# A change to a kernel

A Trainium2 kernel in Tile. Each change is traced through the code before it is run; then its result is given, and at the end why.

## The inputs

From the reference program:

~~~python
D_MODEL = 1024
BATCH = 1
SEQ = 512
DEPTH = 1
RET_HEADS = 4
RET_DV = D_MODEL // RET_HEADS
RET_DK = RET_DV // 2
RET_CHUNK = 128
SC_WIDTH = D_MODEL
CONV_WIDTH = 3
NSA_DH = 64
NSA_HEADS = D_MODEL // NSA_DH
NSA_KV_HEADS = 4
NSA_HPG = NSA_HEADS // NSA_KV_HEADS
CMP_BLOCK = 32
CMP_STRIDE = 16
CMP_HIDDEN = 256
SLC_BLOCK = 64
N_SELECT = 16
WINDOW = 512
Q_CHUNK = 64
D_FF = ((8 * D_MODEL // 3 + 127) // 128) * 128
N_BRANCH = 3
EPS = 1e-6
NEG = -1e30
FORCE = 1e6
RET_QK_W = RET_HEADS * RET_DK
RET_V_W = RET_HEADS * RET_DV
NSA_Q_W = NSA_HEADS * NSA_DH
NSA_KV_W = NSA_KV_HEADS * NSA_DH
IN_SPLITS = (RET_QK_W, RET_QK_W, RET_V_W, RET_V_W, SC_WIDTH, SC_WIDTH, SC_WIDTH,
             NSA_Q_W, 6 * NSA_KV_W, 3 * NSA_HEADS, N_BRANCH * D_MODEL)
IN_WIDTH = sum(IN_SPLITS)
IN_OFFSETS = tuple(np.cumsum(IN_SPLITS)[:-1].tolist())
DN_HEADS = 4
DN_HEAD_DIM = 128
DN_WIDTH = DN_HEADS * DN_HEAD_DIM
DN_QKV_WIDTH = 3 * DN_WIDTH
DN_CONV = 4
DN_CHUNK = 64
SWA_HEADS = 8
def setup_inputs(seed=0):
    out = dict(first_inputs(seed))
    for name, value in second_inputs(seed + 1).items():
        if name != "x":
            out[name + "_2"] = value
    return out
def setup_inputs(seed=0):
    import zlib
    import numpy as np
    out = dict(_drawn_inputs(seed))
    spreads = {}
    factors = {'ret_norm_w': 8.0,
     'nsa_cmp_pos': 8.0,
     'ffn_norm_w': 3.63,
     'attn_norm_2': 4.7,
     'dn_out_norm_2': 7.789,
     'swa_q_norm_2': 8.0,
     'swa_k_norm_2': 8.0,
     'swa_sinks_2': 64.0,
     'rel_bias_2': 21.542,
     'ffn_norm_2': 14.244}
    for name, (base, spread) in spreads.items():
        noise = np.random.default_rng([zlib.crc32(name.encode()), seed]).standard_normal(out[name].shape)
        drawn = base * np.exp(spread * noise) if base else spread * noise
        out[name] = __import__('jax').numpy.asarray(drawn.astype(out[name].dtype))
    for name, factor in factors.items():
        out[name] = (out[name] * factor).astype(out[name].dtype)
    return out
~~~

## The kernel

This version passes the check below. Parts that the changes do not touch are left out, as marked.

~~~python
import math
from contextlib import ExitStack
import numpy as np
import concourse.bass as bass
import concourse.tile as tile
from concourse import mybir
F32 = mybir.dt.float32
F32R = mybir.dt.float32r
I32 = mybir.dt.int32
AF = mybir.ActivationFunctionType
OP = mybir.AluOpType
AX = mybir.AxisListType
T = 512
NT = 4
D = 1024
KD = 8
FF = 2816
NF = FF // 128
# ... lines 19 to 28 left out
V_KG = V_QG + 1
V_PK = V_KG + 1
V_PV = V_PK + 16
V_N = V_PV + 16
R_RET = 0
R_DNO = 1024
# ... lines 35 to 37 left out
R_N = R_DT + 4
def _f(a):
    return np.ascontiguousarray(a, dtype=np.float32)
def _tiles(w):
    k, n = w.shape
    return np.ascontiguousarray(w.reshape(k // 128, 128, n // 128, 128).transpose(2, 1, 0, 3))
# ... lines 44 to 77 left out
        same = (p[:, None] // (2 * b)) == (cols[None] // (2 * b))
# ... lines 79 to 104 left out
def nsa_head(j, s):
    p, i = divmod(j, 4)
    return 8 * p + 4 * s + i
def prep(i):
    i = {k: np.asarray(v) for k, v in i.items()}
    a = {}
    a["xT"] = np.ascontiguousarray(i["x"][0].T.reshape(KD, 128, T).transpose(1, 0, 2))
# ... lines 112 to 114 left out
    for n, k in (("rq", 512), ("rk", 512), ("rv", 1024), ("rg", 1024), ("sb", 1024), ("sc", 1024), ("sx", 1024),
                 ("nq", 1024), ("kc", 256), ("vc", 256), ("ks", 256), ("vs", 256), ("kw", 256), ("vw", 256),
# ... lines 117 to 119 left out
    perm = np.concatenate([np.arange(64) + 64 * nsa_head(j, s) for j in range(8) for s in range(2)])
    a["w_kcvc"] = _tiles(np.concatenate([o["kc"], o["vc"]], 1))
    a["w_kswk"] = _tiles(np.concatenate([o["ks"], o["kw"]], 1))
    a["w_nq"] = _tiles(o["nq"][:, perm])
    a["w_rqk"] = _tiles(np.concatenate([o["rq"], o["rk"]], 1))
    a["w_sc"] = np.ascontiguousarray(np.stack([_tiles(o["sc"]), _tiles(o["sx"]), _tiles(o["sb"])], 1))
    a["w_mg"] = _tiles(o["mg"])
    a["w_vs"] = _blocks(o["vs"], [256])[0]
    a["w_vw"] = _blocks(np.concatenate([o["vw"], o["ng"]], 1), [304])[0]
    a["w_rv"] = np.stack(_blocks(o["rv"], [256] * 4))
# ... lines 130 to 136 stand in the diff
    a["w_fd"] = _tiles(i["w_ffn_down"][0])
    a["cw1"] = np.ascontiguousarray(i["nsa_cmp_w1"][0].reshape(2, 16, 128, 256).transpose(0, 2, 1, 3))
    a["cw2"] = np.ascontiguousarray(i["nsa_cmp_w2"][0].reshape(2, 2, 128, 64).transpose(2, 0, 1, 3))
    a["cw2"] = np.concatenate([a["cw2"], a["cw2"]], 3)
    w = i["w_in_2"][0]
    qkv, z, ba, sq, sk, sv, gt = np.split(w, [1536, 2048, 2056, 2568, 2696, 2824], axis=1)
    a["x_qkv"] = _tiles(qkv)
    p2 = np.concatenate([np.arange(64) + 64 * h for j in range(4) for h in (j, 4 + j)])
    a["x_sqk"] = _tiles(np.concatenate([sq[:, p2], sk], 1))
    a["x_zb"] = np.stack(_blocks(np.concatenate([sv, ba, z], 1), [324, 324]))
    a["x_gt"] = _tiles(gt)
    a["x_bd"] = _tiles(i["w_branch_dn_2"][0])
    a["x_bs"] = _tiles(i["w_branch_swa_2"][0])
    a["x_wo"] = _tiles(i["w_out_2"][0])
    a["x_gu"] = np.ascontiguousarray(np.stack([_tiles(i["w_gate_2"][0]), _tiles(i["w_up_2"][0])], 1))
    a["x_dn"] = _tiles(i["w_down_2"][0])
    pos = i["nsa_cmp_pos"][0].reshape(2, 16, 128)
# ... lines 154 to 159 left out
    v += [pos[0].T, pos[1].T]
    a["vecs"] = np.ascontiguousarray(np.concatenate(v, 1))
    a["rows"] = np.concatenate([i["ret_norm_w"][0], i["dn_out_norm_2"][0], i["swa_sinks_2"][0], i["dn_a_log_2"][0],
# ... lines 163 to 165 left out
    for k, names in enumerate(C_SETS):
# ... lines 167 to 170 left out
class Kern:
    def __init__(self, tc, A, out, ctx, dbg=None):
        self.tc, self.nc, self.A, self.out, self.dbg = tc, tc.nc, A, out, dbg or {}
        P = lambda n, b, **k: ctx.enter_context(tc.tile_pool(name=n, bufs=b, **k))
        self.cp = P("consts", 1)
        self.up = P("units", 16)
        self.wp = P("weights", 2)
        self.sp = P("work", 2)
        self.pp = P("psum", 2, space=bass.MemoryType.PSUM)
        self.dp = P("scratch", 1, space=bass.MemoryType.DRAM)
        self.last = self.first = None
    def unit(self, dt=F32, shape=(128, 4, 512)):
        return self.up.tile(list(shape), dt, name="u")
    def units(self, n, dt=F32):
        ts = [self.unit(dt) for _ in range((n + 3) // 4)]
        return lambda k, c=slice(None): ts[k // 4][:, k % 4, c]
    def ps(self, kind, bufs):
        return self.pp.tile([128, 512], F32, name=kind, bufs=bufs)
    def psg(self):
        return self.ps("g", 2)
    def pss(self):
        return self.ps("s", 2)
    def pst(self):
        return self.ps("t", 2)
    def tmp(self, n=512, tag="w"):
        return self.sp.tile([128, 512], F32, name=tag, bufs={"w": 5, "st": 3, "sm": 2, "PT": 2}[tag])[:, :n]
    def small(self, name, n, bufs=2, dt=F32):
        return self.sp.tile([128, n], dt, name=name, bufs=bufs)
    def after(self, ins, dep):
        if dep is not None:
            self.tc.add_manual_dep(ins.ins, dep.ins.name,
                                   mybir.DependencyInfo(mybir.DependencyClass.NoSync, mybir.DependencyReason.DATA),
                                   reason="keeps its place")
        return ins
    def load(self, dst, src, dep=None):
        return self.after(self.nc.gpsimd.dma_start(dst, src), dep)
# ... lines 207 to 211 left out
    def const(self, n):
        s, o, k = C_OFF[n]
        return self.consts[s][:, o:o + k]
    def load_consts(self, s):
        t = self.cp.tile([128, C_LEN[s] if s == 0 else max(C_LEN[1:])], F32, name="c0" if s == 0 else "c1")
        self.load(t[:, :C_LEN[s]], self.A[f"consts{s}"], self.last)
        self.consts[s] = t
    def mm(self, out, l, r, start, stop):
        self.last = self.nc.tensor.matmul(out, l, r, start=start, stop=stop)
        return self.last
    def split(self, hi, lo, src, scale=None):
        nc = self.nc
        if scale is None:
            nc.scalar.activation(hi, src, AF.Copy)
            nc.vector.tensor_sub(lo, src, hi.bitcast(F32))
# ... lines 227 to 233 stand in the diff
        n = int(np.prod(ap.shape[1:]))
# ... lines 235 to 247 stand in the diff
            for k in range(n):
                s = slice(k * 128, (k + 1) * 128)
                q = k0 + k
                self.mm(p, wh[:, s], xh(q), q == 0, False)
                self.mm(p, wh[:, s], xl(q), False, False)
                self.mm(p, wl[:, s], xh(q), False, q == nk - 1)
        return p
    def gemm_nat(self, w, n, xh, xl, evac):
        step = 1024 // n
        ch = []
        for k0 in range(0, KD, step):
            m = min(step, KD - k0)
            ch.append((k0, m) + self.weight(w[:, k0:k0 + m, :]))
        for t in range(NT):
            p = self.psg()
            for k0, m, wh, wl in ch:
                for k in range(m):
                    s = slice(k * n, (k + 1) * n)
                    q = k0 + k
                    ts = slice(t * 128, (t + 1) * 128)
                    self.mm(p[:, :n], xh(q, ts), wh[:, s], q == 0, False)
                    self.mm(p[:, :n], xh(q, ts), wl[:, s], False, False)
                    self.mm(p[:, :n], xl(q, ts), wh[:, s], False, q == KD - 1)
            evac(t, p)
    def rsqrt(self, v, n, name="rs"):
        nc = self.nc
        y = self.small(name + "y", n, 1, dt=I32)
        nc.vector.tensor_scalar(y, v.bitcast(I32), 1, None, op0=OP.logical_shift_right)
        nc.vector.tensor_scalar(y, y, -1.0, 1597463007.0, op0=OP.mult, op1=OP.add)
        y = y.bitcast(F32)
        a = self.small(name + "a", n, 1)
        r = self.small(name + "r", n)
# ... lines 280 to 299 left out
    def row_bcast(self, r, name="R"):
        p = self.ps("o", 1)
        for t in range(NT):
            self.nc.tensor.transpose(p[:, t * 128:(t + 1) * 128], r[:, t:t + 1].to_broadcast([128, 128]), self.ident)
        R = self.cp.tile([128, 512], F32, name=name)
        self.nc.vector.tensor_copy(R, p)
        return R
    def square_add(self, acc, k, x, scale=None):
        nc = self.nc
        sq = acc[0] if k == 0 else self.tmp(tag="sm")
        if scale is None:
            nc.scalar.activation(sq, x, AF.Square)
        else:
            nc.scalar.activation(sq, x, AF.Square, scale=scale)
        if k == KD - 1:
            acc.append(sq)
        elif k:
            nc.vector.tensor_add(acc[0], acc[0], sq)
    def accum(self, name="acc"):
        return [self.cp.tile([128, 512], F32, name=name)]
    def finish_norm(self, acc):
        nc = self.nc
        r = self.rsqrt(self.mean_eps(self.colsum(acc)), 4)
        self.set_norm(r)
    def set_norm(self, r):
        nc = self.nc
        self.r = self.cp.tile([128, 4], F32, name="rkeep")
        self.rh = self.cp.tile([128, 4], F32, name="rhkeep")
        nc.vector.tensor_copy(self.r, r)
        nc.vector.tensor_scalar(self.rh, r, 0.5, None, op0=OP.mult)
        self.R = self.row_bcast(r)
    def scaled(self, p, out=None):
        t = self.tmp() if out is None else out
        self.nc.vector.tensor_mul(t, p, self.R)
        return t
    def setup(self):
        nc, A = self.nc, self.A
        self.vecs = self.cp.tile([128, V_N], F32, name="vecs")
        nc.scalar.dma_start(self.vecs, A["vecs"])
# ... lines 339 to 345 stand in the diff
        acc = self.accum()
        for k in range(KD):
            self.split(xh(k), xl(k), x(k), self.vec(NORM1 + k))
        self.xh, self.xl = xh, xl
        self.consts = {}
        self.load_consts(0)
        self.load_consts(1)
        self.rows = self.cp.tile([128, R_N - R_DNO], F32, name="rows")
        self.load(self.rows, A["rows"][:, R_DNO:R_N].to_broadcast([128, R_N - R_DNO]))
        self.ident = self.const("ident")
        for k in range(KD):
            self.square_add(acc, k, x(k))
        self.finish_norm(acc)
        self.first = first
    def conv(self, dst, src, w, nt, stride, j):
        nc = self.nc
        nc.scalar.activation(dst, src, AF.Copy, scale=self.vec(w + (nt - 1) * stride + j))
# ... lines 363 to 376 stand in the diff
        gl = self.sp.tile([128, 2, 128], F32, name="zz", bufs=3)
        for hh in range(2):
            p = self.ps("o", 1)
            for i in range(16):
                self.mm(p[:, :128], w1[i // 8][:, i % 8, hh * 128:(hh + 1) * 128], blk[:, i, :], i == 0, i == 15)
            x = self.tmp(128)
            nc.scalar.activation(x, p[:, :128], AF.Copy)
            y = self.tmp(128)
            nc.vector.tensor_mul(y, x, x)
            nc.vector.tensor_scalar(y, y, 0.044715, 1.0, op0=OP.mult, op1=OP.add)
            nc.vector.tensor_mul(y, y, x)
            nc.scalar.activation(y, y, AF.Tanh, scale=math.sqrt(2.0 / math.pi))
            nc.vector.scalar_tensor_tensor(y, y, 1.0, x, op0=OP.add, op1=OP.mult)
            nc.vector.tensor_scalar(gl[:, hh, :], y, 0.5, None, op0=OP.mult)
# ... lines 391 to 461 stand in the diff
        q = self.tmp()
        nc.vector.scalar_tensor_tensor(q, p, 0.125, self.R, op0=OP.mult, op1=OP.mult)
        st = [self.sp.tile([128, 512], F32R, name="st", bufs=3) for s in range(2)]
        for s in range(2):
            rows, oth = slice(64 * s, 64 * s + 64), slice(64 - 64 * s, 128 - 64 * s)
# ... lines 467 to 555 stand in the diff
        for k in range(nk):
            p = self.pst()
            for t in range(NT):
                nc.tensor.transpose(p[:, t * 128:(t + 1) * 128], src(t, slice(k * 128, (k + 1) * 128)), self.ident)
            self.split(yh(k), yl(k), p)
        return yh, yl
    def ret_proj(self):
        nc, A = self.nc, self.A
        rot = self.unit(shape=(128, 2, 512))
        self.load(rot, A["rot"].rearrange("p (a c) -> p a c", a=2), self.last)
        nc.vector.tensor_mul(rot, rot, self.R[:, None, :].to_broadcast([128, 2, 512]))
        q, k = self.units(4), self.units(4)
        for j in range(8):
            p = self.gemm(A["w_rqk"][j], self.xh, self.xl)
            dst = q(j) if j < 4 else k(j - 4)
            b = self.tmp()
            nc.vector.tensor_mul(dst, p, rot[:, 0, :])
            nc.vector.tensor_mul(b[0:64], p[64:128], rot[64:128, 1, :])
            nc.vector.tensor_mul(b[64:128], p[0:64], rot[0:64, 1, :])
            nc.gpsimd.tensor_add(dst, dst, b)
        rv = [self.unit(shape=(128, 2, 1024)) for _ in range(2)]
        for h in range(RH):
            def ev(t, p):
                nc.scalar.activation(rv[t // 2][:, t % 2, h * 256:(h + 1) * 256], p[:, :256], AF.Copy, scale=self.r[:, t:t + 1])
            self.gemm_nat(A["w_rv"][h], 256, self.xh, self.xl, ev)
        self.rq, self.rk, self.rv = q, k, rv
    def ret_attn(self):
        nc, A = self.nc, self.A
        w = self.unit(shape=(128, 1024))
        self.load(w, A["rows"][:, R_RET:R_RET + 1024].to_broadcast([128, 1024]), self.last)
        nc.vector.tensor_scalar(w, w, 0.5, None, op0=OP.mult)
        self.ry = [self.unit(shape=(128, 2, 1024)) for _ in range(2)]
        for h in range(RH):
            dec = self.tmp()
            self.load(dec, A["decay"][:, h * 512:(h + 1) * 512], self.last)
            ST = self.unit()
            for k in range(NT):
                N = 512 - 128 * k
                S = self.pss()
# ... lines 595 to 597 left out
            def ev(t, p):
                y = self.ry[t // 2][:, t % 2, hc]
                nc.scalar.activation(y, p[:, :256], AF.Tanh, scale=self.rh[:, t:t + 1])
                nc.vector.scalar_tensor_tensor(y, y, 1.0, p[:, :256], op0=OP.add, op1=OP.mult)
                nc.gpsimd.tensor_mul(y, y, w[:, hc])
            self.gemm_nat(A["w_rg"][h], 256, self.xh, self.xl, ev)
            mv = self.sp.tile([128, 4, 2], F32, name="mv", bufs=2)
            for t in range(NT):
                O = self.pst()[:, :256]
# ... lines 607 to 613 left out
            v = self.small("rvv", 4)
            nc.vector.tensor_scalar(v, mv[:, :, 1], EPS, None, op0=OP.add)
            r = self.rsqrt(v, 4, "rt")
            nc.vector.tensor_mul(r, r, self.r)
            for t in range(NT):
                y = self.ry[t // 2][:, t % 2, hc]
                nc.scalar.activation(y, y, AF.Copy, scale=r[:, t:t + 1])
    def short_conv(self, n):
        nc, A = self.nc, self.A
        if n == 0:
            self.R2 = self.cp.tile([128, 512], F32, name="R2")
            nc.gpsimd.tensor_mul(self.R2, self.R, self.R)
            self.sch, self.scl = self.units(KD, F32R), self.units(KD, F32R)
        pc = self.gemm(A["w_sc"][n, 0], self.xh, self.xl)
        sc = self.tmp()
        nc.vector.tensor_mul(sc, pc, self.R2)
        px = self.gemm(A["w_sc"][n, 1], self.xh, self.xl)
        nc.vector.tensor_mul(sc, sc, px)
        c = self.tmp()
        self.conv(c, sc, V_SC, 3, 8, n)
        nc.gpsimd.tensor_mul(c, c, self.R)
        pb = self.gemm(A["w_sc"][n, 2], self.xh, self.xl)
        nc.vector.tensor_mul(c, c, pb)
        self.split(self.sch(n), self.scl(n), c)
    def gate(self, w):
        th = self.scaled(self.gemm(w, self.xh, self.xl))
        self.nc.scalar.activation(th, th, AF.Tanh, scale=0.5)
        return th
    def merge(self, gates, out_w, yh, yl, merged, first, nk=KD):
        nc = self.nc
        for n in range(KD):
            th = gates(n)
            p = self.gemm(out_w[n], yh, yl, nk)
            if first:
                nc.vector.scalar_tensor_tensor(merged(n), th, 1.0, p, op0=OP.add, op1=OP.mult)
# ... lines 649 to 659 stand in the diff
        acc = self.accum()
        acc2 = self.accum("R2") if scale is not None else None
        store = self.dp.tile([KD, 128, 512], F32, name=name)
        for n in range(KD):
            r = res(n)
            p = self.gemm(w[n], yh, yl, nk)
            nc.vector.tensor_add(r, r, p)
            self.split(xh(n), xl(n), r, norm(n))
            self.square_add(acc, n, r)
            if scale is not None:
                self.square_add(acc2, n, r, scale(n))
            nc.gpsimd.dma_start(store[n], r)
            self.dump(f"{name}_{n}", r)
        self.xh, self.xl = xh, xl
        return store, acc, acc2
    def reload(self, src):
        r = self.tmp(tag="st")
        self.load(r, src, self.last)
        return r
    def ffn1(self):
        nc, A = self.nc, self.A
        gh, gl = self.units(NF, F32R), self.units(NF, F32R)
        for n in range(NF):
            ta = self.scaled(self.gemm(A["w_fu"][n, 0], self.xh, self.xl))
            a = self.tmp()
            self.conv(a, ta, V_FC, 3, 44, n)
            th = ta
            nc.scalar.activation(th, a, AF.Tanh, scale=0.5)
            tv = self.scaled(self.gemm(A["w_fu"][n, 1], self.xh, self.xl))
            v = self.tmp()
            self.conv(v, tv, V_FC, 3, 44, NF + n)
            nc.vector.scalar_tensor_tensor(a, th, 1.0, a, op0=OP.add, op1=OP.mult)
            nc.gpsimd.tensor_mul(a, a, v)
            self.split(gh(n), gl(n), a, 0.5)
        return gh, gl
    def block1(self):
        A = self.A
        self.nsa_raw_keys()
        self.nsa_compress()
        self.nsa_keys()
# ... lines 700 to 721 stand in the diff
        fw2 = self.cp.tile([128, 8], F32, name="fw2")
        self.nc.vector.tensor_mul(fw2, self.vecs[:, NORM_FIN:NORM_FIN + 8], self.vecs[:, NORM2:NORM2 + 8])
        return self.stream(A["w_fd"], gh, gl, NF, lambda n: self.reload(x1[n]), lambda n: fw2[:, n:n + 1],
                           lambda n: self.vec(NORM_FIN + n), "x2")
    def entry2(self, acc, acc2):
        nc = self.nc
        r1 = self.rsqrt(self.mean_eps(self.colsum(acc), name="m1"), 4, "n1")
        m2 = self.small("m2", 4)
        nc.vector.tensor_mul(m2, r1, r1)
        nc.vector.scalar_tensor_tensor(m2, self.colsum(acc2)[:, :4], 1.0 / D, m2, op0=OP.mult, op1=OP.mult)
        nc.vector.tensor_scalar(m2, m2, EPS, None, op0=OP.add)
# ... lines 733 to 736 left out
    def dn_inputs(self):
        nc, A = self.nc, self.A
        kq = [self.unit(shape=(128, 2, 4, 2, 128)) for _ in range(2)]
        self.kq = [kq[h // 2][:, h % 2] for h in range(4)]
        self.kN = self.unit(shape=(128, 16, 128))
        ss = self.sp.tile([128, 32], F32, name="dnss", bufs=1)
        late = []
        def sums(kind, h, src):
            p = self.pst()
            for t in range(NT):
                nc.tensor.transpose(p[:, t * 128:(t + 1) * 128], src[:, t, :], self.ident)
            if kind == 0:
                nc.scalar.activation(self.kN[:, h * 4:h * 4 + 4, :].rearrange("p t c -> p (t c)"), p, AF.Copy)
            jk = self.small("sj", 128, 1)
            for t in range(NT):
                i = kind * 16 + t * 4 + h
                nc.scalar.activation(jk, p[:, t * 128:(t + 1) * 128], AF.Square, accum_out=ss[:, i:i + 1])
        for j in range(8):
# ... lines 755 to 758 left out
            dst = self.kq[h][:, :, kind, :]
            c4, th4 = [a.rearrange("p (t c) -> p t c", t=4) for a in (c, th)]
# ... lines 761 to 773 left out
        nc.scalar.activation(t, c, AF.Tanh, scale=0.5)
        return c, t
    def to_tokens(self, src, dst, h, scale):
# ... lines 777 to 779 left out
        for t in range(NT):
            i = t * 4 + h
            self.nc.scalar.activation(dst[:, h * 4 + t, :], p[:, t * 128:(t + 1) * 128], AF.Copy,
                                      scale=self.dg[scale][:, i:i + 1])
# ... lines 784 to 790 left out
        nc, A = self.nc, self.A
# ... lines 792 to 808 left out
    def dn_gates(self):
        nc = self.nc
        self.load_consts(2)
        S = lambda n, w=16: self.sp.tile([128, w], F32, name="dg_" + n, bufs=1)
        v3 = lambda a: a.rearrange("p (t h) -> p t h", t=4)
        row = lambda o, w: self.rows[:, None, o - R_DNO:o - R_DNO + w].to_broadcast([128, 4, w])
# ... lines 815 to 820 left out
        nc.scalar.activation(ab, ab, AF.Ln, bias=1.0)
# ... lines 822 to 830 left out
        gl = S("gl")
# ... lines 832 to 836 left out
        for h in range(4):
# ... lines 838 to 843 left out
            t4 = self.tmp().rearrange("p (t c) -> p t c", t=4)
# ... lines 845 to 848 left out
            N = self.dn_N[:, h * 4:h * 4 + 4, :]
# ... lines 850 to 867 left out
    def dn_blocks(self, dn):
        nc = self.nc
        zz = lambda: self.sp.tile([128, 16, 16], F32, name="zz", bufs=3)
        N, Y, W = zz(), zz(), zz()
# ... lines 872 to 881 left out
        X = self.unit(shape=(128, 16, 128))
        nc.sync.dma_start(X, self.rows_of(self.dn_x))
        return X
    def dn_inverse(self):
# ... lines 886 to 911 left out
        X = self.dn_blocks(dn)
# ... lines 913 to 938 left out
    def dn_scan(self):
        nc = self.nc
        d = self.dg
        S = [None] * 4
# ... lines 943 to 964 left out
                p3 = self.ps("o2", 1)
# ... lines 966 to 1001 left out
    def bias_rows(self):
        nc, A = self.nc, self.A
        misc = self.misc
# ... lines 1005 to 1009 left out
        row = misc[:8, 1536:1920]
        nc.vector.tensor_copy(row, p[:8, :384])
        self.bias = dr = self.dp.tile([8, 128, 384], F32, name="bd")
        nc.gpsimd.dma_start(dr, row[:, None, :].to_broadcast([8, 128, 384]))
    def bias_table(self):
        self.tab = self.unit(shape=(128, 8, 256))
        dr = self.bias
        src = bass.AP(tensor=dr.tensor, offset=dr.offset + 127, ap=[[383, 128], [128 * 384, 8], [1, 256]])
        self.load(self.tab, src, self.last)
    def swa_proj(self):
        nc, A = self.nc, self.A
# ... lines 1021 to 1048 left out
        for s in range(2):
            rows, oth = slice(64 * s, 64 * s + 64), slice(64 - 64 * s, 128 - 64 * s)
# ... lines 1051 to 1055 left out
    def swa_head(self, j, s):
# ... lines 1057 to 1059 left out
        rows, oth = slice(64 * s, 64 * s + 64), slice(64 - 64 * s, 128 - 64 * s)
        q = self.swq(j)
        st = self.sp.tile([128, 512], F32R, name="st", bufs=3)
# ... lines 1063 to 1066 left out
        O = self.ps("o2", 1)
        for u in range(2):
            lg = self.sp.tile([128, 512], F32, name="sm", bufs=2).rearrange("p (a c) -> p a c", a=2)
            for v in range(2):
                nb = 2 * u + v
                S = self.pss()[:, :256]
# ... lines 1073 to 1083 left out
            us = slice(2 * u, 2 * u + 2)
# ... lines 1085 to 1089 left out
            pt = self.pst()
# ... lines 1091 to 1094 left out
            PT = self.sp.tile([128, 512], F32, name="PT", bufs=2)
# ... lines 1096 to 1105 left out
        nc.scalar.activation(es, m, AF.Exp, bias=sink)
# ... lines 1107 to 1110 left out
    def gates2(self, g, ns):
        u = self.units(len(ns))
        for i, n in enumerate(ns):
            g[n] = u(i)
            self.scaled(self.gemm(self.A["x_gt"][n], self.xh, self.xl), g[n])
            self.nc.scalar.activation(g[n], g[n], AF.Tanh, scale=0.5)
    def ffn2(self):
        nc, A = self.nc, self.A
        gh, gl = self.units(NF, F32R), self.units(NF, F32R)
        for n in range(NF):
            t = self.scaled(self.gemm(A["x_gu"][n, 0], self.xh, self.xl))
            th = self.tmp()
            nc.scalar.activation(th, t, AF.Tanh, scale=0.5)
            nc.gpsimd.tensor_mul(t, t, self.R)
            nc.vector.scalar_tensor_tensor(th, th, 1.0, t, op0=OP.add, op1=OP.mult)
            pu = self.gemm(A["x_gu"][n, 1], self.xh, self.xl)
            nc.vector.tensor_mul(th, th, pu)
            self.split(gh(n), gl(n), th, 0.5)
        return gh, gl
    def block2(self, x2, acc, acc2):
        nc, A = self.nc, self.A
        self.entry2(acc, acc2)
# ... lines 1133 to 1139 left out
        gates = [None] * 16
        self.gates2(gates, range(8, 16))
        self.bias_table()
        self.swa_proj()
        for j in range(4):
            for s in range(2):
                self.swa_head(j, s)
        ydn = self.dn_out()
        self.gates2(gates, range(8))
        merged = self.units(KD)
        yh, yl = self.to_kmajor(lambda t, c: self.ysw[:, t, c], 4)
# ... lines 1151 to 1157 stand in the diff
            self.dump(f"x3_{n}", r)
            return r
        x4, acc, _ = self.stream(A["x_wo"], mh, ml, KD, res, lambda n: self.vec(NORM_F2 + n), name="x4")
        self.finish_norm(acc)
        gh, gl = self.ffn2()
        for n in range(KD):
            r = self.reload(x4[n])
            p = self.gemm(A["x_dn"][n], gh, gl, NF)
            nc.vector.tensor_add(r, r, p)
            nc.sync.dma_start(self.out[n * 128:(n + 1) * 128, :], r)
def build(tc, A, out, dbg=None, stop=None):
# ... lines 1169 to 1172 left out
def kernel(**inputs):
# ... lines 1174 to 1177 left out
    arrays, A = {}, {}
    for n, v in a.items():
        arrays[f"in_{n}"] = v
        A[n] = nc.dram_tensor(f"in_{n}", v.shape, F32, kind="ExternalInput").ap()
# ... lines 1182 to 1186 left out
~~~

## The check

Each version is built for the chip and then run in the instruction-level simulator with its race detector on. The run must end, and the outputs must be finite and agree with the reference within bounds. A version can fail by a data race, a semaphore race, a deadlock, NaN or inf, wrong values, a read of memory that it has not written, or a refusal by the build. The simulator fills memory that was never written with NaN and refuses most reads of bytes that still belong to an earlier tile. Tile gives a tile its slot at its first write; tiles of one tag take their slots in the order in which the code first writes them, while other ready work may be reordered; a deadlock over slots is found when the kernel is built.

## Change 1, to the kernel above

~~~diff
--- before.py
+++ after.py
@@ -130,7 +130,7 @@
     a["w_rg"] = np.stack(_blocks(o["rg"], [256] * 4))
     a["w_ro"] = _tiles(i["w_ret_out"][0])
     a["w_so"] = _tiles(i["w_sc_out"][0])
-    a["w_no"] = _tiles(i["w_nsa_out"][0])
+    a["w_no"] = _tiles(i["w_nsa_out"][0][perm])
     a["w_mo"] = _tiles(i["w_mix_out"][0])
     up = _tiles(i["w_ffn_up"][0])
     a["w_fu"] = np.ascontiguousarray(np.stack([up[:NF], up[NF:]], 1))
@@ -227,7 +227,7 @@
         else:
             nc.scalar.activation(hi, src, AF.Copy, scale=scale)
             nc.vector.scalar_tensor_tensor(lo, src, scale, hi.bitcast(F32), op0=OP.mult, op1=OP.subtract)
-    def weight(self, ap):
+    def weight(self, ap, parts=1):
         if self.first is not None:
             w, self.first = self.first, None
             return w
@@ -235,13 +235,16 @@
         if len(ap.shape) == 3:
             ap = ap.rearrange("p k c -> p (k c)")
         wf = self.wp.tile([128, 1024], F32, name="wf", bufs=2)
-        self.nc.sync.dma_start(wf[:, :n], ap)
         wh = self.wp.tile([128, 1024], F32R, name="wh", bufs=3)
         wl = self.wp.tile([128, 1024], F32R, name="wl", bufs=3)
-        self.split(wh[:, :n], wl[:, :n], wf[:, :n])
+        cs = [slice(i * n // parts, (i + 1) * n // parts) for i in range(parts)]
+        for c in cs:
+            self.nc.sync.dma_start(wf[:, c], ap[:, c])
+        for c in cs:
+            self.split(wh[:, c], wl[:, c], wf[:, c])
         return wh, wl
-    def gemm(self, w, xh, xl, nk=KD):
-        p = self.psg()
+    def gemm(self, w, xh, xl, nk=KD, p=None):
+        p = self.psg() if p is None else p
         for k0 in range(0, nk, 8):
             n = min(8, nk - k0)
             wh, wl = self.weight(w[:, k0:k0 + n, :])
@@ -339,7 +342,7 @@
         x = self.units(KD)
         for k in range(KD):
             (nc.scalar if k % 2 else nc.gpsimd).dma_start(x(k), A["xT"][:, k, :])
-        first = self.weight(A["w_kcvc"][0])
+        first = self.weight(A["w_kcvc"][0], 2)
         self.ones = self.cp.tile([128, 1], F32, name="ones")
         nc.vector.memset(self.ones, 1.0)
         xh, xl = self.units(KD, F32R), self.units(KD, F32R)
@@ -363,14 +366,17 @@
         for i in range(1, nt):
             nc.vector.scalar_tensor_tensor(dst[:, i:], src[:, :T - i], self.vec(w + (nt - 1 - i) * stride + j), dst[:, i:],
                                            op0=OP.mult, op1=OP.add)
-    def compress(self, which, K2, pos):
+    def compress_loads(self, which):
         nc, A = self.nc, self.A
         w1 = self.unit(shape=(128, 8, 256)), self.unit(shape=(128, 8, 256))
         for s in range(2):
             self.load(w1[s], A["cw1"][which, :, s * 8:(s + 1) * 8, :], self.last)
         blk = self.unit(shape=(128, 16, 128))
+        self.after(nc.gpsimd.memset(blk, 0.0), self.last)
+        return w1, blk
+    def compress(self, w1, blk, K2, pos):
+        nc, A = self.nc, self.A
         b4 = blk.rearrange("p i (g c) -> p i g c", g=4)
-        self.after(nc.gpsimd.memset(blk, 0.0), self.last)
         for i in range(16):
             src = K2[:, :, 2 * i:2 * i + 481:16]
             nc.vector.tensor_scalar(b4[:, i, :, :31], src, self.vec(pos + i), None, op0=OP.add)
@@ -391,71 +397,82 @@
         return gl
     def nsa_raw_keys(self):
         nc, A = self.nc, self.A
-        self.K2 = []
+        self.K2, self.cw = [], []
         for which in range(2):
             K = self.unit(shape=(128, 4, 512))
             for pair in range(2):
-                p = self.gemm(A["w_kcvc"][which * 2 + pair], self.xh, self.xl)
+                p = self.gemm(A["w_kcvc"][which * 2 + pair], self.xh, self.xl, KD, self.pss() if which else None)
                 t = self.scaled(p)
                 for s in range(2):
                     rows = slice(64 * s, 64 * s + 64)
                     g = 2 * pair + s
                     nc.scalar.activation(K[0:64, g, :], t[rows, :], AF.Copy)
-                    nc.gpsimd.tensor_copy(K[64:128, g, 0:511], t[rows, 1:512])
+                    nc.vector.tensor_copy(K[64:128, g, 0:511], t[rows, 1:512])
             nc.gpsimd.memset(K[64:128, :, 511:512], 0.0)
+            self.cw.append(self.compress_loads(which))
             self.K2.append(K)
     def nsa_compress(self):
         nc, A = self.nc, self.A
-        misc = self.unit(shape=(128, 2048))
-        cw2 = misc[:, 0:512].rearrange("p (a b c) -> p a b c", a=2, b=2)
+        misc = self.unit(F32R, (128, 2048))
+        cw2 = self.tmp(tag="st").rearrange("p (a b c) -> p a b c", a=2, b=2)
         self.load(cw2, A["cw2"], self.last)
-        gl = self.compress(0, self.K2[0], V_PK)
+        gl = self.compress(*self.cw[0], self.K2[0], V_PK)
         p = self.ps("o", 1)
         for hh in range(2):
             self.mm(p[:, :128], cw2[:, 0, hh, :], gl[:, hh, :], hh == 0, hh == 1)
-        self.kcT = misc[:, 512:640]
-        nc.scalar.activation(self.kcT, p[:, :128], AF.Copy)
-        gl = self.compress(1, self.K2[1], V_PV)
-        vcd = misc[:, 1024:2048].rearrange("p (g a c) -> p g a c", g=4, a=4)
-        for g in range(4):
+        self.kch = misc[:, 1536:1728].rearrange("p (a c) -> p a c", a=2)
+        self.kcl = self.small("sr", 128, dt=F32R).rearrange("p (a c) -> p a c", a=2)
+        nc.vector.tensor_scalar(self.kch[:, :, 32:64], self.ident[:, 0:64].rearrange("p (a c) -> p a c", a=2), 0.0, None, op0=OP.mult)
+        nc.vector.tensor_scalar(self.kcl, self.ident.rearrange("p (a c) -> p a c", a=2), 0.0, None, op0=OP.mult)
+        src = p[:, :128].rearrange("p (a s c) -> p a s c", a=2, s=2)
+        for s in range(2):
+            rows, oth = slice(64 * s, 64 * s + 64), slice(64 - 64 * s, 128 - 64 * s)
+            hi = self.kch[:, :, 64 * s:64 * s + 32]
+            nc.scalar.activation(hi, src[:, :, s, :], AF.Copy)
+            nc.vector.tensor_sub(self.kcl[rows, :, 32 * s:32 * s + 32], src[rows, :, s, :], hi[rows].bitcast(F32))
+        gl = self.compress(*self.cw[1], self.K2[1], V_PV)
+        self.vcd = vcd = [self.small("sq2", 128)[:64] for pair in range(2)]
+        for pair in range(2):
             p = self.ps("o", 1)
-            gb = self.tmp(256).rearrange("p (a b c) -> p a b c", a=2, b=4)
-            nc.gpsimd.tensor_copy(gb, gl[:, :, None, g * 32:(g + 1) * 32].to_broadcast([128, 2, 4, 32]))
             for hh in range(2):
-                self.mm(p[:, :64], gb[:, hh].rearrange("p a c -> p (a c)"), cw2[:, 1, hh, 0:64], hh == 0, hh == 1)
-            nc.vector.tensor_mul(vcd[:, g], p[:, None, :64].to_broadcast([128, 4, 64]),
-                                 self.const("band")[:, :, None].to_broadcast([128, 4, 64]))
-        self.vcd = vcd
+                self.mm(p[:64, :64], gl[:, hh, pair * 64:(pair + 1) * 64], cw2[:, 1, hh, 0:64], hh == 0, hh == 1)
+            for s in range(2):
+                nc.vector.tensor_scalar(vcd[pair][:, s * 64:(s + 1) * 64], p[:64, :64], self.const("band")[:64, s:s + 1], None, op0=OP.mult)
+        b = [misc[:, o:o + 512] for o in (0, 512, 1024)] + [self.cp.tile([128, 512], F32R, name="acc")]
+        self.pbuf, self.pn = ((b[1], b[2]), (b[0], b[3])), 0
     def nsa_keys(self):
         nc, A = self.nc, self.A
         xh, xl = self.xh, self.xl
-        self.KH, self.KL = [], self.unit(F32R)
+        self.KH, self.KL = [self.unit(F32R, (128, 2, 2, 512)) for _ in range(2)], self.unit(F32R)
         for br in range(2):
-            KH = self.unit(F32R)
-            self.KH.append(KH)
             for pair in range(2):
+                KH = self.KH[pair][:, :, br, :]
                 p = self.gemm(A["w_kswk"][br * 2 + pair], xh, xl)
                 t = self.tmp()
                 nc.vector.scalar_tensor_tensor(t, p, -1.0, self.R, op0=OP.mult, op1=OP.mult)
                 KL = self.KL[:, br * 2 + pair, :]
                 for s in range(2):
                     rows, oth = slice(64 * s, 64 * s + 64), slice(64 - 64 * s, 128 - 64 * s)
-                    g = 2 * pair + s
-                    nc.scalar.activation(KH[rows, g, :], t[rows, :], AF.Copy)
-                    nc.scalar.activation(KH[oth, g, :], t[rows, :], AF.Copy)
-                    nc.vector.tensor_sub(KL[rows, :], t[rows, :], KH[rows, g, :].bitcast(F32))
-        self.V = self.unit(shape=(128, 4, 2, 256))
+                    nc.scalar.activation(KH[rows, s, :], t[rows, :], AF.Copy)
+                    nc.scalar.activation(KH[oth, s, :], t[rows, :], AF.Copy)
+                    nc.vector.tensor_sub(KL[rows, :], t[rows, :], KH[rows, s, :].bitcast(F32))
+        self.V = [self.unit(F32R, (128, 4, 4, 128)) for _ in range(2)]
         self.gates = self.cp.tile([128, 4, 48], F32, name="gates")
+        def ev(br, t, p):
+            src = p[:, :256].rearrange("p (g d) -> p g d", g=4)
+            hi, lo = self.V[br][:, t, :, 0:64], self.V[br][:, t, :, 64:128]
+            r = self.r[:, t:t + 1]
+            nc.scalar.activation(hi, src, AF.Copy, scale=r)
+            nc.vector.scalar_tensor_tensor(lo, src, r, hi.bitcast(F32), op0=OP.mult, op1=OP.subtract)
         def ev_s(t, p):
-            nc.scalar.activation(self.V[:, t, 0, :], p[:, :256], AF.Copy, scale=self.r[:, t:t + 1])
+            ev(0, t, p)
         def ev_w(t, p):
-            nc.scalar.activation(self.V[:, t, 1, :], p[:, :256], AF.Copy, scale=self.r[:, t:t + 1])
+            ev(1, t, p)
             nc.scalar.activation(self.gates[:, t, :], p[:, 256:304], AF.Tanh, scale=self.rh[:, t:t + 1])
         self.gemm_nat(A["w_vs"], 256, xh, xl, ev_s)
         self.gemm_nat(A["w_vw"], 304, xh, xl, ev_w)
         nc.vector.tensor_scalar(self.gates, self.gates, 0.5, 0.5, op0=OP.mult, op1=OP.add)
-        self.y = self.unit(shape=(128, 2, 1024)), self.unit(shape=(128, 2, 1024))
-        self.Sc = self.unit(shape=(128, 4, 16, 32))
+        self.y = self.units(8)
     def nsa_query(self, j):
         nc = self.nc
         p = self.gemm(self.A["w_nq"][j], self.xh, self.xl)
@@ -467,89 +484,118 @@
             nc.scalar.activation(st[s][rows], q[rows, :], AF.Copy)
             nc.vector.tensor_sub(st[s][oth], q[rows, :], st[s][rows].bitcast(F32))
         return st
-    def nsa_cmp_scores(self, j, st):
-        nc = self.nc
-        c = self.ps("o", 1)
+    def nsa_cmp(self, j, st):
+        nc = self.nc
+        pair = j // 4
+        c = self.ps("o", 1)[:64]
         for s in range(2):
-            h = nsa_head(j, s)
-            g = h // 4
-            for t in range(NT):
-                self.mm(c[:, (s * 4 + t) * 32:(s * 4 + t) * 32 + 32], st[s][:, t * 128:(t + 1) * 128].bitcast(F32),
-                        self.kcT[:, g * 32:(g + 1) * 32], True, True)
-            nc.vector.tensor_add(self.Sc[:, :, h, :], c[:, s * 128:(s + 1) * 128].rearrange("p (t c) -> p t c", t=4),
-                                 self.const("cmask").rearrange("p (t c) -> p t c", t=4))
-    def nsa_head_attn(self, j, s, st):
-        nc = self.nc
-        h = nsa_head(j, s)
-        g, pair = h // 4, h // 8
-        rows = slice(64 * s, 64 * s + 64)
-        O = self.ps("o2", 1).rearrange("p (t b d) -> p t b d", t=4, b=2)
-        den = self.small("den", 8)
-        mn = self.small("mn", 8)
-        for br in range(2):
-            for t in range(NT):
-                ix = t * 2 + br
-                L = (t + 1) * 128
-                N = max(L, 256)
-                q = slice(t * 128, (t + 1) * 128)
-                S = self.pss()
-                self.mm(S[:, :N], st[:, q], self.KH[br][:, g, :N], True, False)
-                self.mm(S[:, :N], st[rows, q], self.KL[rows, br * 2 + pair, :N], False, True)
-                sm = self.sp.tile([128, 512], F32, name="sm", bufs=2)
-                nc.vector.tensor_tensor_reduce(out=sm[:, :L], in0=S[:, :L], in1=self.const("causal")[:, 512 - L:512], scale=1.0,
-                                               scalar=3e38, op0=OP.add, op1=OP.min, accum_out=mn[:, ix:ix + 1])
-                nc.scalar.activation(sm[:, :L], sm[:, :L], AF.Exp, bias=mn[:, ix:ix + 1], scale=-1.0,
-                                     accum_out=den[:, ix:ix + 1])
-                pt = self.pst()
-                for k in range(t + 1):
-                    nc.tensor.transpose(pt[:, k * 128:(k + 1) * 128], sm[:, k * 128:(k + 1) * 128], self.ident)
-                PT = self.sp.tile([128, 512], F32, name="PT", bufs=2)
-                if (t + br) % 2:
-                    nc.vector.tensor_copy(PT[:, :L], pt[:, :L])
-                else:
-                    nc.scalar.activation(PT[:, :L], pt[:, :L], AF.Copy)
-                for k in range(t + 1):
-                    self.mm(O[:, t, br, :], PT[:, k * 128:(k + 1) * 128], self.V[:, k, br, g * 64:(g + 1) * 64], k == 0, k == t)
-        sc = self.small("scl", 8)
-        nc.vector.reciprocal(sc, den)
-        gv = self.gates.rearrange("p t (h b) -> p t h b", b=3)
-        nc.vector.tensor_mul(sc.rearrange("p (t b) -> p t b", b=2), sc.rearrange("p (t b) -> p t b", b=2), gv[:, :, h, 1:3])
-        to = self.tmp()
-        nc.vector.tensor_mul(to.rearrange("p (i d) -> p i d", d=64), O.rearrange("p t b d -> p (t b) d"),
-                             sc[:, :, None].to_broadcast([128, 8, 64]))
-        t4 = to.rearrange("p (t b d) -> p t b d", t=4, b=2)
-        for u in range(2):
-            dst = self.y[u][:, :, h * 64:(h + 1) * 64]
-            nc.gpsimd.tensor_add(dst, t4[:, 2 * u:2 * u + 2, 0, :], t4[:, 2 * u:2 * u + 2, 1, :])
-    def nsa_cmp_out(self):
-        nc = self.nc
-        Sc = self.Sc.rearrange("p t h c -> p (t h) c")
-        mx = self.small("cmx", 64, 1)
-        nc.vector.tensor_reduce(mx, Sc, axis=AX.X, op=OP.max)
-        nc.vector.tensor_sub(Sc, Sc, mx[:, :, None].to_broadcast([128, 64, 32]))
-        nc.scalar.activation(Sc, Sc, AF.Exp)
-        nc.vector.tensor_reduce(mx, Sc, axis=AX.X, op=OP.add)
+            rows = slice(64 * s, 64 * s + 64)
+            self.mm(c, self.kch[:, pair, 32 * s:32 * s + 64], st[s], s == 0, False)
+            self.mm(c, self.kcl[rows, pair, :], st[s][rows], False, s == 1)
+        cs = self.tmp()[:64]
+        nc.scalar.activation(cs, c, AF.Copy)
+        c = self.ps("o", 1)[:, :256]
+        for t in range(NT):
+            nc.tensor.transpose(c[:, t * 64:(t + 1) * 64], cs[:, t * 128:(t + 1) * 128], self.ident[:64, :64])
+        c4 = c.rearrange("p (t s c) -> p t s c", t=4, s=2)
+        P = self.tmp(256)
+        P3 = P.rearrange("p (i c) -> p i c", c=32)
+        mask = self.const("cmask").rearrange("p (t c) -> p t c", t=4)
+        nc.vector.tensor_add(P.rearrange("p (t s c) -> p t s c", t=4, s=2), c4, mask[:, :, None, :].to_broadcast([128, 4, 2, 32]))
+        mx = self.small("cmx", 8)
+        m3 = mx[:, :, None].to_broadcast([128, 8, 32])
+        nc.vector.tensor_reduce(mx, P3, axis=AX.X, op=OP.max)
+        nc.gpsimd.tensor_sub(P3, P3, m3)
+        nc.scalar.activation(P, P, AF.Exp)
+        nc.vector.tensor_reduce(mx, P3, axis=AX.X, op=OP.add)
         nc.vector.reciprocal(mx, mx)
         gv = self.gates.rearrange("p t (h b) -> p t h b", b=3)
-        m4 = mx.rearrange("p (t h) -> p t h", t=4)
-        nc.vector.tensor_mul(m4, m4, gv[:, :, :, 0])
-        nc.vector.tensor_scalar(m4[:, 0, :], m4[:, 0, :], self.const("any1"), None, op0=OP.mult)
-        nc.vector.tensor_mul(Sc, Sc, mx[:, :, None].to_broadcast([128, 64, 32]))
+        h = nsa_head(j, 0)
+        nc.vector.tensor_mul(mx.rearrange("p (t s) -> p t s", s=2), mx.rearrange("p (t s) -> p t s", s=2), gv[:, :, h:h + 5:4, 0])
+        nc.vector.tensor_scalar(mx[:, 0:2], mx[:, 0:2], self.const("any1"), None, op0=OP.mult)
+        nc.gpsimd.tensor_mul(P3, P3, m3)
+        pt = self.pst()
         for t in range(NT):
-            pt = self.pst()
-            for g in range(4):
-                nc.tensor.transpose(pt[:, g * 128:(g + 1) * 128],
-                                    self.Sc[:, t, 4 * g:4 * g + 4, :].rearrange("p h c -> p (h c)"), self.ident)
-            PT = self.sp.tile([128, 512], F32, name="PT", bufs=2)
-            nc.scalar.activation(PT, pt, AF.Copy)
-            for u in range(2):
-                O = self.ps("o2", 1)
+            nc.tensor.transpose(pt[:64, t * 128:(t + 1) * 128], P[:, t * 64:(t + 1) * 64], self.ident)
+        PT = self.tmp()
+        nc.scalar.activation(PT[:64], pt[:64], AF.Copy)
+        C = self.ps("o", 1)
+        self.mm(C, self.vcd[pair], PT[:64], True, True)
+        nc.scalar.activation(self.y(j), C, AF.Copy)
+    def nsa_head_attn(self, j, s, st):
+        nc = self.nc
+        h = nsa_head(j, s)
+        pair, g = j // 4, 2 * (j // 4) + s
+        rows, oth = slice(64 * s, 64 * s + 64), slice(64 - 64 * s, 128 - 64 * s)
+        KH, KL = self.KH[pair], self.KL
+        O = self.ps("o2", 1)
+        den, mn, sc = self.small("den", 8), self.small("mn", 8), self.small("scl", 8)
+        gv = self.gates.rearrange("p t (h b) -> p t h b", b=3)
+        causal = self.const("causal")
+        def softmax(out, S, ix):
+            L = S.shape[1]
+            nc.vector.tensor_tensor_reduce(out=out, in0=S, in1=causal[:, 512 - L:512], scale=1.0, scalar=3e38, op0=OP.add,
+                                           op1=OP.min, accum_out=mn[:, ix:ix + 1])
+            nc.scalar.activation(out, out, AF.Exp, bias=mn[:, ix:ix + 1], scale=-1.0, accum_out=den[:, ix:ix + 1])
+        def scores(t, br):
+            q, N = slice(t * 128, (t + 1) * 128), (t + 1) * 128
+            S = self.pss()[:, :N]
+            self.mm(S, st[:, q], KH[:, s, br, :N], True, False)
+            self.mm(S, st[rows, q], KL[rows, br * 2 + pair, :N], False, True)
+            return S
+        S0 = self.pss()[:, :256].rearrange("p (b k) -> p b k", b=2)
+        self.mm(S0, st[:, 0:128], KH[:, s, :, 0:128], True, False)
+        self.mm(S0, st[rows, 0:128], KL[rows, pair:4:2, 0:128], False, True)
+        early = [self.tmp(tag=n) for n in ("sm", "PT")]
+        for br in range(2):
+            softmax(early[br][:, 0:128], S0[:, br, :], br * 2)
+        for u in range(2):
+            for br in range(2):
+                if u == 0:
+                    parts = [early[br][:, 0:128], early[br][:, 128:384]]
+                    softmax(parts[1], scores(1, br), br * 2 + 1)
+                else:
+                    parts = []
+                    for t in (2, 3):
+                        parts.append(self.tmp((t + 1) * 128, ("sm", "PT")[t - 2]))
+                        softmax(parts[-1], scores(t, br), 4 + br * 2 + t - 2)
+                us = slice(4 * u + 2 * br, 4 * u + 2 * br + 2)
+                nc.vector.reciprocal(sc[:, us], den[:, us])
+                nc.vector.tensor_mul(sc[:, us], sc[:, us], gv[:, 2 * u:2 * u + 2, h, 1 + br])
                 for v in range(2):
-                    g = 2 * u + v
-                    self.mm(O[:, v * 256:(v + 1) * 256], PT[:, g * 128:(g + 1) * 128],
-                            self.vcd[:, g].rearrange("p a d -> p (a d)"), True, True)
-                dst = self.y[t // 2][:, t % 2, u * 512:(u + 1) * 512]
-                nc.vector.tensor_add(dst, dst, O)
+                    ix = us.start + v
+                    if v:
+                        nc.scalar.activation(parts[v], parts[v], AF.Copy, scale=sc[:, ix:ix + 1])
+                    else:
+                        nc.vector.tensor_scalar(parts[v], parts[v], sc[:, ix:ix + 1], None, op0=OP.mult)
+                for kp in range(u + 1):
+                    diag = kp == u
+                    pt = self.pst()
+                    for kk in range(2):
+                        k = 2 * kp + kk
+                        for v in range(2):
+                            if k <= 2 * u + v:
+                                c = (1 - kk) * 256 + v * 128
+                                nc.tensor.transpose(pt[:, c:c + 128], parts[v][:, k * 128:(k + 1) * 128], self.ident)
+                    self.pn += 1
+                    ph, pl = self.pbuf[self.pn % 2]
+                    c0 = 128 if diag else 0
+                    if diag:
+                        nc.gpsimd.memset(ph[:, 0:128].bitcast(F32), 0.0)
+                        nc.gpsimd.memset(pl[:, 0:128].bitcast(F32), 0.0)
+                    self.split(ph[:, c0:], pl[:, c0:], pt[:, c0:])
+                    for kk in range(2):
+                        k = 2 * kp + kk
+                        cs = slice((1 - kk) * 256, (2 - kk) * 256)
+                        o = O[:, u * 256:(u + 1) * 256]
+                        w = self.V[br][:, k, g, :]
+                        self.mm(o, w, ph[:, cs], br == 0 and k == 0, False)
+                        self.mm(o, w, pl[:, cs], False, br == 1 and k == 2 * u + 1)
+        y = self.y(j)
+        lo = self.tmp()
+        nc.scalar.activation(lo[rows], O[oth], AF.Copy)
+        nc.vector.tensor_add(y[rows], y[rows], O[rows])
+        nc.gpsimd.tensor_add(y[rows], y[rows], lo[rows])
     def to_kmajor(self, src, nk):
         nc = self.nc
         yh, yl = self.units(nk, F32R), self.units(nk, F32R)
@@ -649,11 +695,11 @@
             else:
                 nc.vector.scalar_tensor_tensor(th, th, 1.0, p, op0=OP.add, op1=OP.mult)
                 nc.gpsimd.tensor_add(merged(n), merged(n), th)
-    def halve_split(self, merged):
-        mh, ml = self.units(KD, F32R), self.units(KD, F32R)
+    def split_all(self, src, scale=None):
+        hi, lo = self.units(KD, F32R), self.units(KD, F32R)
         for n in range(KD):
-            self.split(mh(n), ml(n), merged(n), 0.5)
-        return mh, ml
+            self.split(hi(n), lo(n), src(n), scale)
+        return hi, lo
     def stream(self, w, yh, yl, nk, res, norm, scale=None, name="x1"):
         nc = self.nc
         xh, xl = self.units(KD, F32R), self.units(KD, F32R)
@@ -700,22 +746,21 @@
         st = self.nsa_query(0)
         for j in range(8):
             nxt = self.nsa_query(j + 1) if j < 7 else None
-            self.nsa_cmp_scores(j, st)
+            self.nsa_cmp(j, st)
             for s in range(2):
                 self.nsa_head_attn(j, s, st[s])
             self.short_conv(j)
             st = nxt
-        self.nsa_cmp_out()
         merged = self.units(KD)
         gate = lambda o: (lambda n: self.gate(A["w_mg"][o + n]))
         self.merge(gate(8), A["w_so"], self.sch, self.scl, merged, True)
         self.ret_proj()
         self.ret_attn()
-        yh, yl = self.to_kmajor(lambda t, c: self.y[t // 2][:, t % 2, c], KD)
+        yh, yl = self.split_all(self.y)
         self.merge(gate(16), A["w_no"], yh, yl, merged, False)
         yh, yl = self.to_kmajor(lambda t, c: self.ry[t // 2][:, t % 2, c], KD)
         self.merge(gate(0), A["w_ro"], yh, yl, merged, False)
-        mh, ml = self.halve_split(merged)
+        mh, ml = self.split_all(merged, 0.5)
         x1, acc, _ = self.stream(A["w_mo"], mh, ml, KD, lambda n: self.reload(A["xT"][:, n, :]), lambda n: self.vec(NORM_F1 + n))
         self.finish_norm(acc)
         gh, gl = self.ffn1()
@@ -1151,7 +1196,7 @@
         self.merge(lambda n: gates[8 + n], A["x_bs"], yh, yl, merged, True, 4)
         yh, yl = self.to_kmajor(lambda t, c: ydn[:, t, c], 4)
         self.merge(lambda n: gates[n], A["x_bd"], yh, yl, merged, False, 4)
-        mh, ml = self.halve_split(merged)
+        mh, ml = self.split_all(merged, 0.5)
         def res(n):
             r = self.reload(x2[n])
             nc.vector.scalar_tensor_tensor(r, r, self.vec(NORM_FIN + n), self.R1, op0=OP.mult, op1=OP.mult)
~~~

### Trace

1. Hunks in order.
- `w_no` rows are permuted by `perm`.
- `weight` gains `parts`, and `gemm` accepts a PSUM tile. The first weight loads in 2 halves of `wf`.
- `compress_loads` is split off: 3 units of tag `u` per branch, loaded in `nsa_raw_keys`. Branch 1 uses `pss`, and the shifted copy moves to VectorE.
- `nsa_compress`: `misc` becomes F32R; `cw2` moves to tag `st`; new `kch`, `kcl` (tag `sr`), `vcd` (tag `sq2`), `pbuf` (3 slices of `misc` and a tile of tag `acc`).
- `nsa_keys`: `KH` is stored per pair, `V` is split into hi and lo, `y` becomes `units(8)`, `Sc` is removed.
- `nsa_cmp` is new (tags `o`, `t`, `w`). `nsa_head_attn` is rewritten (tags `o2`, `s`, `t`, `sm`, `PT`). `nsa_cmp_out` is removed.
- `split_all` replaces `halve_split` and one `to_kmajor`.

2. Slots of tag `st`, `bufs=3`. Does `cw2` close a cycle? Its last reader is the `vcd` matmul in `nsa_compress`, before any `nsa_query`, so it is freed in time. In the loop, query 0 takes 2 slots and query 1 takes the third plus one more. Its fourth tile waits for `st[0]` of j=0. That tile is read by `nsa_cmp(0)` and head s=0, and neither needs `nxt`. The waiting writes hold only `q`, 1 slot of `w`.

3. Tag `w`, 5 slots. With `q` held, `nsa_cmp` adds `cs`, `P` and `PT`. These are at most 4 with `q`, and `cs` dies after the four transposes. Head s=0 needs `lo` only after its score matmuls have released `st[0]`. No cycle forms.

4. Tag `o`, 1 slot. `nsa_cmp` takes 3 tiles in turn. The first is read by the copy into `cs`. The second is written from `cs` and read by the `tensor_add` into `P`. `C` is written from `PT`, which depends on `P`. Each tile is released before the next is written. The bank count stays 2+2+2+1+1 = 8.

5. Tag `u`, 16 slots. During raw keys: `xh`, `xl` 4, `K` 2, `cw` 6, giving 12, and `misc` makes 13. The 2 `x` units die after `square_add`. After compression, 8 are freed, leaving 5. In attention: `KH` 2, `KL` 1, `V` 2, `y` 2, `sch`/`scl` 4, giving 16 with those 5. `merged` needs 2 more after the loop, when `misc`, `KH`, `KL` and `V` are dead. The count just fits.

6. Tags `sm` and `PT`, 2 slots each. `early` holds one of each through u=0, both branches. At u=1 each branch takes one of each. Branch 0 takes the second slots and branch 1 reuses the slots of `early`, which are already consumed. This closes.

7. `kch` covers 192 columns, as 2 pairs of 96. Columns 32:64 are zeroed. `hi` writes 0:32 for s=0 and 64:96 for s=1, on all 128 partitions. The read `kch[:, pair, 32*s:32*s+64]` gives [group 0, zero] for s=0 and [zero, group 1] for s=1. `kcl` is zeroed in full, then its diagonal blocks are written. `cw2` is duplicated along columns, so `hi` appears on both partition halves, matching the hi/lo stack in `st`. Every byte read has been written.

8. The group in `nsa_cmp`. `c = self.ps("o", 1)[:64]` receives four matmuls: a full-K one with start, then `self.kcl[rows, pair, :]` against `st[0][0:64]`, a full-K one, then `kcl[64:128]` against `st[1][64:128]`. The Trainium skill's "PSUM — Partial Sum Buffer" states that different row tiles of one tiling mode must not write one bank at the same time. Here a row-0 tile and a row-64 tile write the same bank, with a full-array matmul between them. The Trainium skill's "TensorE: Matmul & The Clock Gate" states that matmuls start and end in program order. The full-array matmul occupies all row groups between the two, so they are not neighbours. This remains a possible bank-conflict report, not a certain one.

9. Operand rules. All four matmuls in step 8 are F32R on both sides, with a 64-column stationary operand and output at partition 0. The PSUM page mentions float32r matmuls with 70 columns running, so fewer than 128 columns is legal. `S0` uses a 3-D moving operand `KH[:, s, :, 0:128]` of 256 elements, within one partition row. `KL[rows, pair:4:2]` selects indices pair and pair+2, equal to `br*2+pair`. The GpSimd operands `P3`, `m3`, `ph`, `pl`, `y`, `lo` are all SBUF. `tensor_add(y[rows], y[rows], O[rows])` has one PSUM input. The memsets write F32R buffers through an F32 view; whether the build accepts that for a float32r matmul input, the Trainium skill does not say.

10. Transposes into `pt`. For u=0, kp=0: k=0 writes columns 256:384 and 384:512; k=1 writes only v=1 at 128:256. Columns 0:128 stay unwritten, and the split starts at `c0` = 128 while the memsets zero `ph` and `pl` there. For u=1, kp=0, all four blocks are written and `c0` = 0. For u=1, kp=1, k=2 writes both blocks, k=3 writes only 128:256, and the slice 384:512 of `parts[1]` fits its 512 columns. No unwritten column is read.

11. Accumulation in `O`. The start flag fires at br=0, k=0 for u=0 and again for u=1. The second start clears the bits of the bank after group u=0 has ended, leaving its data readable. The groups do not interleave. Partitions 0:64 hold V-hi terms and 64:128 hold V-lo terms. For s=0 and s=1 alike, `O[rows]` plus `lo` from `O[oth]` gives the full sum.

12. Index bookkeeping. For u=0, `ix` = br*2+t; for u=1, 4+br*2+(t-2). `us` starts at 4u+2br, covering tokens 2u and 2u+1, matching `gv[:, 2*u:2*u+2, h, 1+br]`. In `nsa_cmp`, `h:h+5:4` picks h and h+4, the heads of s=0 and s=1. The causal slice for t=0 is `causal[:, 384:512]`, as before.

13. `vcd` masks with `band[:64, s]`, formerly a 128×4 block mask for 4 groups of 32 partitions. Its definition is left out; the old use implies the needed block form. `C` then holds head s on partitions 64s:64s+64, and row 128j+64s+d matches `perm`, so `w_no` agrees. `y(j)` is written in full before the heads add to it.

14. Tag `acc`, 1 slot. The setup accumulator dies in `finish_norm`; the `pbuf` tile dies after attention, before `stream`. Tags `sr` and `sq2` may be shared with left-out lines of block 2; their uses are not printed. `pn` = 1 takes `(b[0], b[3])` first, written before its read. SBUF does not grow.

15. Forecast. No certain fault appears. The riskiest new access is the read of `ph[:, cs]` over columns 0:128 on diagonal steps, closed by the two `nc.gpsimd.memset` lines. A build objection to F32R handling and the row-tile pair of step 8 remain possible. A pass is forecast.

Verdict before the run: it passes the check (chance of passing: 62 in 100).

### Result

The version failed with a data race.

~~~text
PsumBankConflict: PSUM bank conflict (core 0): PE WRITE(o_994) and the earlier PE WRITE(o_994) both use PSUM bank 0, partitions 0-31, and nothing orders them: the earlier instruction is PE instruction #516 and engine PE is only synchronized with PE instructions through #490. PSUM collision: two Tensor Engine matmuls from different row tiles (stationary operands at SBUF partitions 0 and 64, tiling mode 64x128) write the same PSUM bank quadrant (partitions 0-63 and 0-63) without ordering. The PE array runs different row tiles of one tiling mode concurrently; on trn2 this is NRT error 1004 (PSUM_COLLISION) at 4 or more fp32 columns per matmul and silently wrong sums at 1-2 columns.
Prior Instruction I-996 :  PE Matmult out=[dt.float32@o_994_set:[[512, 64], [1, 512]]] in=[dt.float32r@st_949_set:[[512, 64], [1, 512]], dt.float32r@sr_412_set:[[128, 64], [1, 64]]] start_tensor_calc=False stop_tensor_calc=False tile_size=(64, 64) tile_position=(0, 0) 
Current Instruction I-998 :  PE Matmult out=[dt.float32@o_994_set:[[512, 64], [1, 512]]] in=[dt.float32r@st_950_set+32768:[[512, 64], [1, 512]], dt.float32r@sr_412_set+8192:[[128, 64], [1, 64]]] start_tensor_calc=False stop_tensor_calc=True tile_size=(64, 64) tile_position=(64, 0)  update:S[PE_49]+=4
~~~

## Trying a fix

Step 8 found the pair: `I-996` (`st_949`, position (0, 0)) and `I-998` (`st_950`, position (64, 0)) both write `o_994`; for the check, the full-array matmul between them does not order them. The repair needs one row tile: zero-padded, 128-row `kcl` operands per `s`.

~~~diff
--- before.py
+++ after.py
@@ -422,7 +422,8 @@
             self.mm(p[:, :128], cw2[:, 0, hh, :], gl[:, hh, :], hh == 0, hh == 1)
         self.kch = misc[:, 1536:1728].rearrange("p (a c) -> p a c", a=2)
-        self.kcl = self.small("sr", 128, dt=F32R).rearrange("p (a c) -> p a c", a=2)
+        self.kcl = misc[:, 1728:1984].rearrange("p (s a c) -> p s a c", s=2, a=2)
         nc.vector.tensor_scalar(self.kch[:, :, 32:64], self.ident[:, 0:64].rearrange("p (a c) -> p a c", a=2), 0.0, None, op0=OP.mult)
-        nc.vector.tensor_scalar(self.kcl, self.ident.rearrange("p (a c) -> p a c", a=2), 0.0, None, op0=OP.mult)
+        for s in range(2):
+            nc.vector.tensor_scalar(self.kcl[:, s], self.ident.rearrange("p (a c) -> p a c", a=2), 0.0, None, op0=OP.mult)
         src = p[:, :128].rearrange("p (a s c) -> p a s c", a=2, s=2)
         for s in range(2):
@@ -430,5 +431,5 @@
             hi = self.kch[:, :, 64 * s:64 * s + 32]
             nc.scalar.activation(hi, src[:, :, s, :], AF.Copy)
-            nc.vector.tensor_sub(self.kcl[rows, :, 32 * s:32 * s + 32], src[rows, :, s, :], hi[rows].bitcast(F32))
+            nc.vector.tensor_sub(self.kcl[rows, s, :, 32 * s:32 * s + 32], src[rows, :, s, :], hi[rows].bitcast(F32))
         gl = self.compress(*self.cw[1], self.K2[1], V_PV)
         self.vcd = vcd = [self.small("sq2", 128)[:64] for pair in range(2)]
@@ -490,7 +491,6 @@
         c = self.ps("o", 1)[:64]
         for s in range(2):
-            rows = slice(64 * s, 64 * s + 64)
             self.mm(c, self.kch[:, pair, 32 * s:32 * s + 64], st[s], s == 0, False)
-            self.mm(c, self.kcl[rows, pair, :], st[s][rows], False, s == 1)
+            self.mm(c, self.kcl[:, s, pair, :], st[s], False, s == 1)
         cs = self.tmp()[:64]
         nc.scalar.activation(cs, c, AF.Copy)
~~~

All four matmuls into `c` now span 128 rows, so no two row tiles meet in the bank. Zeros in the other half remove any product with the low part of `st[s]`. The 256 columns fit in `misc` between 1728 and 2048, which no printed line uses, so SBUF does not grow. The remaining risk is a later fault that this race hid, in the rewritten attention or the shared tags; a pass is likely. Chance of passing: 80 in 100.

The patched version passed the check.

The pass confirms that `kcl` operands over 128 rows remove the conflict on `c`, and that no fault the check can see lay behind it; the patched version was not run on a chip. It cures the fault: one row tile remains among the four writers. It gives up the 64-row contraction and spends 256 columns of `misc` where `kcl` had 128 of its own. No printed line shows another such pair. One row tile is not the only possible repair, although the try says that the repair needs it: partial sums of the two row tiles in separate banks, added afterwards, would also keep the pair apart.

## Why change 1 failed

The deciding rule is in the Trainium skill's "PSUM — Partial Sum Buffer": different row tiles may not access one bank at the same time, and software must synchronize them. Queue order is no completion wait. If the two writes overlap on a chip, the run ends with error 1004 at 4 or more fp32 columns per matmul; these have 512. Before the change, `nsa_cmp_scores` multiplied all 128 rows of `st[s]` by `kcT`, so no second row tile wrote its bank.

The trace in hindsight. Step 8 named the exact pair and rule, then lowered it: "The full-array matmul occupies all row groups between the two, so they are not neighbours." It assumed without support that an intervening matmul orders the two. The tensor engine page says matmuls start and end in program order, and shows the same of row tiles that overlap, so that order alone does not mean that one ends before a later one starts. The printed code showed `rows` 0:64 and 64:128, one tile `c`, and only PE instructions in between, so nothing gave a wait. The check reports the missing order itself, not an observed overlap, so its refusal was certain, not "possible". Step 15 then said "No certain fault appears", named the read of `ph[:, cs]` behind the memsets as the riskiest access and forecast a pass. The other doubt, F32 memsets into F32R buffers, raised no refusal at the build, and the patched version keeps those lines.

To carry over. When a change adds matmuls from different row tiles of one tiling mode, such as 64-row operands starting at partitions 0 and 64, check whether they write the same PSUM bank and quadrant. Without a completion wait or an explicit drain between them, count it as a conflict even if a 128-row matmul is issued in between.
